# A change to a kernel

A Trainium2 kernel in raw Bass. Each change is traced through the code before it is run; then its result is given, and at the end why.

## The inputs

From the reference program:

~~~python
D_MODEL = 1024
BATCH = 1
SEQ = 256
DEPTH = 2
DEC_BATCH = 8
DEC_SEQ = 4
PAST_LEN = 2048
PAGE_SIZE = 128
N_A_LAYERS = DEPTH // 2
N_B_LAYERS = DEPTH - N_A_LAYERS
N_DENSE = (DEPTH + 1) // 2
N_MOE = DEPTH // 2
CONV_CH = D_MODEL
CONV_W = 31
HEAD_DIM = 64
N_HEADS = D_MODEL // HEAD_DIM
N_KV_HEADS = 4
GROUP = N_HEADS // N_KV_HEADS
WINDOW = 128
BLOCK = WINDOW
NUM_BUCKETS = 32
MAX_DISTANCE = 128
D_FF = 2816
N_EXPERTS = 8
TOP_K = 2
D_FF_EXPERT = 3584
EPS = 1e-6
kernel_name = 'yoco_conformer_swa_sink_moe_step'
_drawn_inputs = setup_inputs
def setup_inputs(seed: int = 0) -> dict:
    key = jax.random.key(seed)
    ks = iter(jax.random.split(key, 40))
    def nrm(shape, scale):
        return jax.random.normal(next(ks), shape, jnp.float32) * scale
    def gain(shape):
        return 1.0 + nrm(shape, 0.02)
    HD = N_HEADS * HEAD_DIM
    return {
        'x_prompt': nrm((BATCH, SEQ, D_MODEL), 1.0),
        'x_sample': nrm((DEC_BATCH, DEC_SEQ, D_MODEL), 1.0),
        'state_conv': nrm((N_A_LAYERS, DEC_BATCH, CONV_W - 1, CONV_CH), 0.5),
        'cache_k_win': nrm((DEC_BATCH, WINDOW, N_KV_HEADS, HEAD_DIM), 1.0),
        'cache_v_win': nrm((DEC_BATCH, WINDOW, N_KV_HEADS, HEAD_DIM), 1.0),
        'g_conv_norm': gain((N_A_LAYERS, D_MODEL)),
        'w_pw1': nrm((N_A_LAYERS, D_MODEL, 2 * CONV_CH), D_MODEL ** -0.5),
        'b_pw1': nrm((N_A_LAYERS, 2 * CONV_CH), 0.02),
        'w_dw': nrm((N_A_LAYERS, CONV_W, CONV_CH), CONV_W ** -0.5),
        'b_dw': nrm((N_A_LAYERS, CONV_CH), 0.02),
        'g_ln': gain((N_A_LAYERS, CONV_CH)),
        'b_ln': nrm((N_A_LAYERS, CONV_CH), 0.02),
        'w_pw2': nrm((N_A_LAYERS, CONV_CH, D_MODEL), CONV_CH ** -0.5),
        'b_pw2': nrm((N_A_LAYERS, D_MODEL), 0.02),
        'g_kv_norm': gain((D_MODEL,)),
        'w_kv': nrm((D_MODEL, 2 * N_KV_HEADS * HEAD_DIM), D_MODEL ** -0.5),
        'g_k_norm': gain((HEAD_DIM,)),
        'g_attn_norm': gain((N_B_LAYERS, D_MODEL)),
        'w_q': nrm((N_B_LAYERS, D_MODEL, HD), D_MODEL ** -0.5),
        'g_q_norm': gain((N_B_LAYERS, HEAD_DIM)),
        'sinks': nrm((N_B_LAYERS, N_HEADS), 1.0),
        'w_o': nrm((N_B_LAYERS, HD, D_MODEL), HD ** -0.5),
        'rel_bias': nrm((NUM_BUCKETS, N_HEADS), 0.5),
        'g_ffn_norm': gain((N_DENSE, D_MODEL)),
        'w_gate': nrm((N_DENSE, D_MODEL, D_FF), D_MODEL ** -0.5),
        'w_up': nrm((N_DENSE, D_MODEL, D_FF), D_MODEL ** -0.5),
        'w_down': nrm((N_DENSE, D_FF, D_MODEL), D_FF ** -0.5),
        'g_moe_norm': gain((N_MOE, D_MODEL)),
        'w_router': nrm((N_MOE, D_MODEL, N_EXPERTS), D_MODEL ** -0.5),
        'w_e_gate': nrm((N_MOE, N_EXPERTS, D_MODEL, D_FF_EXPERT), D_MODEL ** -0.5),
        'w_e_up': nrm((N_MOE, N_EXPERTS, D_MODEL, D_FF_EXPERT), D_MODEL ** -0.5),
        'w_e_down': nrm((N_MOE, N_EXPERTS, D_FF_EXPERT, D_MODEL), D_FF_EXPERT ** -0.5),
    }
def setup_inputs(seed=0):
    import zlib
    import numpy as np
    out = dict(_drawn_inputs(seed))
    spreads = {}
    factors = {'g_kv_norm': 8.09,
     'g_attn_norm': 27.073,
     'g_q_norm': 35.761,
     'sinks': 18.446,
     'g_ffn_norm': 3.633,
     'b_ln': 2.754,
     'g_moe_norm': 8.0}
    for name, (base, spread) in spreads.items():
        noise = np.random.default_rng([zlib.crc32(name.encode()), seed]).standard_normal(out[name].shape)
        drawn = base * np.exp(spread * noise) if base else spread * noise
        out[name] = __import__('jax').numpy.asarray(drawn.astype(out[name].dtype))
    for name, factor in factors.items():
        out[name] = (out[name] * factor).astype(out[name].dtype)
    return out
~~~

## The kernel

This version passes the check below. Parts that the changes do not touch are left out, as marked.

~~~python
from contextlib import ExitStack
import numpy as np
import concourse.bass as bass
from concourse import mybir
F32 = mybir.dt.float32
F32R = mybir.dt.float32r
I32 = mybir.dt.int32
ALU = mybir.AluOpType
ACT = mybir.ActivationFunctionType
AX = mybir.AxisListType
P = 128
D = 1024
KT_D = D // P
SEQ, NB, DS = 256, 8, 4
NS = NB * DS
T = SEQ + NS
TT = [(0, 128), (128, 128), (256, NS)]
CW = 31
HD, NH, NKV, GR = 64, 16, 4, 4
WIN = 128
# ... lines 21 to 30 left out
LAND, RING = 6, 4
RAW = 4
# ... lines 33 to 37 left out
PICKS_AT = 9
NOT_HERE = 4096.0
DVE_CHANNELS = [0, 2, 4, 6]
PE_CHANNELS = [1, 3, 5, 7]
# ... lines 42 to 47 stand in the diff
DOWN_UNITS = -(-KT_D * FH // BPU)
U_PW1 = 0
U_PW2 = U_PW1 + KT_D
U_GU = [U_PW2 + KT_D // 2, 0]
# ... lines 52 to 55 left out
U_V = U_K + 1
U_Q = U_V + 1
U_O = U_Q + KT_D // 2
DENSE = U_O + KT_D // 2
# ... lines 60 to 70 left out
for _name, _n in (("ident", P), ("mean_d", P), ("mean_head", P), ("ones", P), ("before", P),
                  ("iota", SLOTS), ("own_new", 4 * NS), ("tie", NE * NE), ("eps", 1)):
# ... lines 73 to 77 left out
def build(nc, io):
    with ExitStack() as ctx:
        def sb(name, shape, dt=F32, stack=ctx):
            return stack.enter_context(nc.sbuf_tensor(name, shape, dt))
        def sem(name):
            return ctx.enter_context(nc.semaphore(name))
        bank = [ctx.enter_context(nc.psum_tensor(f"bank{i}", [P, 512], F32)) for i in range(8)]
        STAT, MEAN = bank[7], bank[6]
        land = [sb(f"land{i}", [P, UNIT]) for i in range(LAND)]
        w_hi = [sb(f"w_hi{i}", [P, UNIT], F32R) for i in range(RING)]
        w_lo = [sb(f"w_lo{i}", [P, UNIT], F32R) for i in range(RING)]
# ... lines 89 to 94 left out
        sd, rr = stats[:, 0, :], stats[:, 1, :]
        raw = sb("raw", [P, RAW, T])
        g_q8 = sb("g_q8", [P, 1])
        phases = [0]
        def phase(*tensors):
            phases[0] += 1
            with ExitStack() as stack:
                return [sb(f"{n}_{phases[0]}", s, dt, stack) for n, s, dt in tensors]
        conv_mem = phase(("H_hi", [P, KT_D, T], F32R), ("H_lo", [P, KT_D, T], F32R),
                         ("gate_s", [P, 2, T], F32), ("Up", [P, KT_D, SEQ + CW - 1], F32),
                         ("Us", [P, KT_D, NB, DS + CW - 1], F32), ("C", [P, KT_D, T], F32),
                         ("win", [P, NB, DS, CW], F32), ("odd", [P, SEQ], F32), ("w_dw", [P, KT_D, CW], F32),
# ... lines 107 to 109 left out
        _, _, gate_f, A_hi, A_lo = phase(
            ("H_hi", [P, KT_D, T], F32R), ("H_lo", [P, KT_D, T], F32R), ("gate_f", [P, 2, T], F32),
            ("A_hi", [P, FH + 1, T], F32R), ("A_lo", [P, FH + 1, T], F32R))
        attn = [("H_hi", [P, KT_D, T], F32R), ("H_lo", [P, KT_D, T], F32R),
                ("Q", [P, KT_D, T], F32), ("K", [P, 2, T], F32), ("V", [P, 3, 256], F32),
                ("KC", [P, 2, NB, WIN + DS], F32), ("VC", [WIN, NB, 256], F32),
                ("small", [P, 2, 32], F32)]
        _, _, Q, K, V, KC, VC, small, G_hi, G_lo = phase(
            *attn, ("G_hi", [P, KT_D, T], F32R), ("G_lo", [P, KT_D, T], F32R))
        bias, S, pT, SS, bias_o = phase(
# ... lines 120 to 125 stand in the diff
        bias_n = small[:, 0, 28:28 + DS]
        r_tok = small[:, 1, 28:31]
        pTc = sq[:].rearrange("p a t -> p (a t)")[:, 0:512]
        pTn = stats[:].rearrange("p a t -> p (a t)")[0:NS, 0:512]
# ... lines 130 to 137 left out
        (d_hi0, d_hi1, d_lo0, d_lo1, oe_hi, oe_lo, pick, PT, tok, slot_row, back_row, empty_row, slot_gate, next_gate,
         slot_of, gate_of, lg, rt, cmp_, top, trips, xe_hi, xe_lo, xt, silu_g, he, _, heT_hi, heT_lo, y_tok1, y_tok2) = phase(
# ... lines 140 to 142 left out
        Hm, H_tok, zero_rows = phase(*moe, ("Hm", [P, KT_D, T], F32), ("H_tok", [P, 3, D], F32),
                                     ("zero_rows", [SLOTS, D], F32))[-3:]
        oe = phase(*moe[:4], ("oe", [SLOTS, D], F32))[-1]
# ... lines 146 to 150 left out
        def c(name):
            return con[:, CON[name][0]:CON[name][1]]
        ident = c("ident")
        router = vec[:, VEC["router"][0]:VEC["router"][1]].rearrange("p (k e) -> p k e", k=KT_D)
        landed = [sem(f"landed{i}") for i in range(LAND)]
        hi_done = sem("hi_done")
        split = sem("split")
        used = sem("used")
        d_hi_done = sem("d_hi_done")
        d_split = sem("d_split")
        d_used = sem("d_used")
        in_vec, in_con, in_rel, in_state = (sem(n) for n in ("in_vec", "in_con", "in_rel", "in_state"))
        in_x = [sem(f"in_x{i}") for i in range(4)]
        sq_first = [sem("sq_first_even"), sem("sq_first_odd")]
        sq_ready, sq_summed, sd_ready, rr_ready = (sem(n) for n in
                                                   ("sq_ready", "sq_summed", "sd_ready", "rr_ready"))
        sq_added = sem("sq_added")
        raw_ready, h_hi_ready = sem("raw_ready"), sem("h_hi_ready")
        h_ready = [sem("h_ready_even"), sem("h_ready_odd")]
        dve_seq = sem("dve_seq")
        rel_sum, rb_ready, rb_stored = sem("rel_sum"), sem("rb_ready"), sem("rb_stored")
        sig_ready, u_ready, up_zero = sem("sig_ready"), sem("u_ready"), sem("up_zero")
        diag_ready, diag_used, cp_ready = (sem(n) for n in ("diag_ready", "diag_used", "cp_ready"))
        in_dw, cs_ready = (sem(n) for n in ("in_dw", "cs_ready"))
        c_ready, mean_ready, xc_ready, ln_ready = (
            sem(n) for n in ("c_ready", "mean_ready", "xc_ready", "ln_ready"))
        pw2_done, x_conv = sem("pw2_done"), sem("x_conv")
        g_scaled, silu_ready, a_raw, a_hi_ready, a_ready = (
            sem(n) for n in ("g_scaled", "silu_ready", "a_raw", "a_hi_ready", "a_ready"))
        down_done, x_ffn = sem("down_done"), sem("x_ffn")
        kq_done, kq_sq, kq_ms, kq_sd, kq_ready = (
# ... lines 182 to 187 stand in the diff
            sem(n) for n in ("pT_done", "pT_ready", "pv_done", "o_hi_ready", "o_ready"))
        kq_copied = sem("kq_copied")
        qz_zero, kq_scaled, rt_done, rt_ready = (sem(n) for n in ("qz_zero", "kq_scaled", "rt_done", "rt_ready"))
        qz_ready, kc_ready, in_bias_s = sem("qz_ready"), sem("kc_ready"), sem("in_bias_s")
        wo_done, x_attn = sem("wo_done"), sem("x_attn")
        hm_ready, lg_done, lg_ready, htok_done, htok_ready, ex_ready, sel_ready, pos_done, route_ready = (
            sem(n) for n in ("hm_ready", "lg_done", "lg_ready", "htok_done", "htok_ready", "ex_ready",
                             "sel_ready", "pos_done", "route_ready"))
        h_stored, rt_inverse, htok_scaled, rows_placed, rows_ready, gates_ready, xt_ready, oe_hi_ready, zero_made, pick_zero, zero_stored, rows_seen, gate_kept = (
            sem(n) for n in ("h_stored", "rt_inverse", "htok_scaled", "rows_placed", "rows_ready", "gates_ready",
                             "xt_ready", "oe_hi_ready", "zero_made", "pick_zero",
                             "zero_stored", "rows_seen", "gate_kept"))
        P_ready, gathered, xe_hi_ready, xe_ready, PT_done, PT_ready = (
            sem(n) for n in ("P_ready", "gathered", "xe_hi_ready", "xe_ready", "PT_done", "PT_ready"))
        esilu_ready, he_ready, heT_done, heT_hi_ready, heT_ready = (
            sem(n) for n in ("esilu_ready", "he_ready", "heT_done", "heT_hi_ready", "heT_ready"))
        oe_ready, oe_lo_ready, y_done, y_added, y_placed, y_free, y_loaded, back_ready = (
            sem(n) for n in ("oe_ready", "oe_lo_ready", "y_done", "y_added", "y_placed", "y_free", "y_loaded", "back_ready"))
        stored, conv_stored, kv_stored = sem("stored"), sem("conv_stored"), sem("kv_stored")
        STEPS = [(0, 0), (0, 1), (1, 0), (1, 1), None, (2, 0), (2, 1), (3, 0), (3, 1)]
        TURNS = [0]
        for _step in STEPS:
            TURNS.append(TURNS[-1] + (2 if _step is None else _step[1] + 1))
        owner = [i for i in range(len(STEPS)) for _ in range(TURNS[i + 1] - TURNS[i])]
        OUT_STEPS = [i for i, _step in enumerate(STEPS) if _step is None or _step[0] % 2 == 1]
        FIRST_UNITS = [(0, 0), (0, 1), (1, 0), (1, 1)]
        def sample_out(rows, ng, i):
            return bank[6][rows, 256 * ng:256 * ng + 256].rearrange("p (b i g t) -> p i g b t", b=NB, i=2, g=GR)[:, i]
        def sample_rows(dst, rows, ng):
            return dst[rows, GR * ng:GR * ng + GR, SEQ:T].rearrange("p g (b t) -> p g b t", b=NB)
        def unit_read(n):
# ... lines 219 to 230 left out
            if n == U_K:
                return kq_done, 2
            if n == U_V:
                return v_done, 1
            if n < U_O:
                return kq_done, 2 + 2 * (n - U_Q) + 2
            return wo_done, 2 * (n - U_O) + 2
        USED_BEFORE = KT_D + 2 * (FH + DOWN_UNITS - 1)
        def added(q, k):
            return (KT_D - 2) * (q - 2) + k
        def square_home(q, k):
# ... lines 242 to 248 stand in the diff
                return P3[:, :, 0:w]
            return S[:, P_HOME[s], 0:GR * w].rearrange("p (g s) -> p g s", g=GR)
        def toeplitz(head, n_heads, rows, first, cols):
            per_head = P * RLEN
            return bass.AP(tensor=io["rel_rows"].tensor, offset=head * per_head + first,
                           ap=[[RLEN - 1, rows], [per_head, n_heads], [1, cols]])
# ... lines 255 to 258 left out
        def _(sp):
            for i in range(4):
                sp.dma_start(X[:, 2 * i:2 * i + 2, :], io["x"][:, 2 * i:2 * i + 2, :]).then_inc(in_x[i], 16)
            for n in range(DENSE):
# ... lines 263 to 268 left out
            def expert_pass(first_trip):
                with sp.Fori(0, NE) as e:
                    trip = sp.snap(first_trip + e)
                    for u in range(UPE):
                        ch, j = divmod(u, 3)
                        if u < LAND:
                            sp.wait_ge(split, DENSE - LAND + 1 + u)
                        if j < 2:
                            sp.wait_ge(split, trip * (2 * NCH) + (DENSE + 2 * (ch - 2) + j + 1))
                        else:
                            sp.wait_ge(d_split, trip * NCH + (ch + 1))
                        slot = (DENSE + u) % LAND
# ... lines 281 to 295 left out
        def _(pe):
# ... lines 297 to 317 left out
            def mean_of_sum(q):
# ... lines 319 to 321 left out
                pe.matmul(STAT[:, 0:T], c("mean_d"), sq[:, 1, :], start=False, stop=True).then_inc(sq_summed, 1)
# ... lines 323 to 394 left out
            for half in range(2):
# ... lines 396 to 412 left out
                for d in range(KT_D):
                    if KT_D * half + d >= 2:
                        pe.wait_ge(x_ffn, KT_D * half + d - 1)
                    for i in range(FH):
                        f = FH * half + i
                        unit, blk = divmod(FH * d + i, BPU)
# ... lines 419 to 428 left out
            for t in range(2):
# ... lines 430 to 433 left out
                last.then_inc(kq_done, 1)
                if t == 0:
                    mean_of_sum(3)
            def head_mean(i):
                pe.wait_ge(kq_sq, i + 1)
                if i >= 2:
                    pe.wait_ge(kq_sd, i - 1)
# ... lines 441 to 443 left out
            for i, (t0, nt) in enumerate(TT):
                for k in range(KT_D):
                    a = k * 256
                    last = mm3(bank[2 + i // 2][0:nt, 256 * (i % 2):256 * (i % 2) + 256],
                               H(k, t0, t0 + nt), (w_hi[U_V % RING][:, a:a + 256], w_lo[U_V % RING][:, a:a + 256]),
                               k == 0, k == KT_D - 1)
                if i < 2:
                    head_mean(i)
            last.then_inc(v_done, 1)
            pe.wait_ge(rr_ready, 4)
# ... lines 454 to 459 stand in the diff
                pe.wait_ge(kq_copied, t + 1 if t < 2 else max(2, t - 1))
                if t == 2:
                    pe.wait_ge(v_ready, 1)
                for k in range(KT_D):
                    if t == 0:
                        wait_h(4, k)
                    last = mm3(bank[t % 4][:, 0:T], wblock(n, KT_D * (t % 2) + k), G(k),
                               k == 0, k == KT_D - 1)
# ... lines 468 to 505 stand in the diff
                    for _ in range(FILL):
                        pe.matmul(bank[4][:, 0:256], ident, con[:, 0:256], start=True, stop=True)
                pe.wait_ge(pn_ready, s + 1)
                for m in range(TURNS[s], TURNS[s + 1]):
# ... lines 510 to 512 left out
                    for g in range(GR):
                        out = bank[4 + m % 2][:, P * g:P * g + P]
                        if STEPS[s] is None:
                            src = SS[:, g, 0:WIN] if kb == 0 else SS[:, g, WIN:WIN + NS]
                            last = pe.transpose(out if kb == 0 else out[0:NS, :], src, ident)
# ... lines 518 to 520 left out
            def attend(s):
                if STEPS[s] is None:
# ... lines 523 to 525 left out
                    for ng in range(2):
                        out = bank[6][:, 256 * ng:256 * ng + 256]
                        pe.matmul(out, V[0:NS, 2, P * ng:P * ng + P],
                                  pTn.rearrange("p (b n r) -> p b n r", b=NB, n=2)[:, :, ng, :], start=True, stop=False)
                        for b in range(NB):
                            a = 64 * b + 32 * ng
                            last = pe.matmul(out[:, 32 * b:32 * b + 32], VC[:, b, P * ng:P * ng + P],
                                             pTc[:, a:a + 32], start=False, stop=(b == NB - 1))
                    last.then_inc(pv_done, 1)
                    return
                n, b = STEPS[s]
# ... lines 537 to 539 left out
                for kb in range(b + 1):
                    m = TURNS[s] + kb
                    pe.wait_ge(pT_ready, m + 1)
                    last = pe.matmul(bank[6 + b][HD * i:HD * i + HD, :], V[:, kb, HD * n:HD * n + HD],
# ... lines 544 to 552 stand in the diff
                if s >= 1:
                    attend(s - 1)
                turn_probs(s)
            attend(len(STEPS) - 1)
            def squares_of(src):
                for i, (t0, nt) in enumerate(TT):
                    pe.matmul(STAT[0:nt, i:i + 1], src[:, t0:t0 + nt], c("mean_d")[:, 0:1], start=False, stop=False)
            def route_sums(k):
                pe.wait_ge(hm_ready, k + 1)
                if k == 0:
                    pe.wait_ge(pick_zero, 1)
                    pe.matmul(STAT[:, 0:32], ident, pick[:, 0, 0:32], start=True, stop=False)
# ... lines 565 to 569 left out
                for i, (t0, nt) in enumerate(TT):
                    last = pe.matmul(STAT[0:nt, 8 + NE * i:8 + NE * i + NE], Hm[:, k, t0:t0 + nt], router[:, k, :],
                                     start=False, stop=False)
                if k == KT_D - 1:
                    pe.matmul(STAT[:, 0:32], ident, pick[:, 0, 0:32], start=False, stop=True).then_inc(lg_done, 1)
# ... lines 575 to 582 left out
            for d in range(KT_D):
                n = U_O + d // 2
# ... lines 585 to 716 left out
        def _(act):
# ... lines 718 to 720 left out
            def hi_to(m):
                nonlocal n_hi
                while n_hi < min(m, DENSE):
                    n = n_hi
                    act.wait_ge(landed[n % LAND], 16 * (n // LAND + 1))
                    if n >= RING:
                        act.wait_ge(*unit_read(n - RING))
                    cols = DOWN_LAST * P if n in (U_DOWN[0] + DOWN_UNITS - 1, U_DOWN[1] + DOWN_UNITS - 1) else UNIT
                    act.copy(w_hi[n % RING][:, 0:cols], land[n % LAND][:, 0:cols]).then_inc(hi_done, 1)
                    n_hi += 1
            def square(q, src, k):
# ... lines 732 to 737 left out
                act.activation(dst, src[:, k, :], ACT.Square).then_inc(sq_ready, 1)
            def root(q):
                act.wait_ge(sq_summed, KT_D * (q + 1) if q < 2 else 2 * KT_D + q - 1)
                act.activation(sd[:], STAT[:, 0:T], ACT.Sqrt, bias=c("eps")).then_inc(sd_ready, 1)
            def h_hi(a, k, dst):
                m = h_number(a, k)
                act.wait_ge(raw_ready, m + 1)
                act.copy(dst[:, k, :], raw[:, m % RAW, :]).then_inc(h_hi_ready, 1)
# ... lines 746 to 762 left out
            def conv_out(m):
                act.wait_ge(diag_used, len(GROUPS) * (m + 1))
                act.activation(C[:, PE_CHANNELS[m], 0:SEQ], bank[4 + m % 2][:, 0:SEQ], ACT.Identity,
                               bias=v("b_dw", PE_CHANNELS[m])).then_inc(cp_ready, 1)
# ... lines 767 to 770 left out
            for j in range(KT_D):
# ... lines 772 to 775 left out
                act.activation(gate_s[:, j % 2, :], bank[2 * (j % 2) + 1][:, 0:T], ACT.Sigmoid,
                               bias=v("b_g", j)).then_inc(sig_ready, 1)
# ... lines 778 to 792 left out
            for k in range(KT_D):
# ... lines 794 to 796 left out
                act.activation(raw[:, m % RAW, :], C[:, k, :], ACT.Silu, bias=v("b_ln", k)).then_inc(raw_ready, 1)
# ... lines 798 to 804 left out
            hi_to(U_GU[0] + 3)
            root(2)
            hi_to(U_GU[0] + RING)
            act.wait_ge(conv_stored, 32)
            for half in range(2):
                for i in range(FH):
                    f = FH * half + i
                    hi_to(U_GU[half] + i + RING)
# ... lines 813 to 817 left out
                    act.copy(A_hi[:, f % (FH + 1), :], raw[:, f % RAW, :]).then_inc(a_hi_ready, 1)
                for d in range(KT_D):
                    hi_to(U_DOWN[half] + min(DOWN_UNITS, FH * d // BPU) + RING)
# ... lines 821 to 825 left out
                if half == 0:
                    hi_to(U_GU[1] + 3)
            root(3)
            act.dma_start(KC[:], io["kc"]).then_inc(in_kc, 16)
            act.dma_start(VC[:], io["vc"]).then_inc(in_vc, 16)
            hi_to(U_K + RING)
            def head_copy(i):
                act.wait_ge(kq_done, i + 1)
                act.copy(K[:, i, :] if i < 2 else Q[:, i - 2, :], bank[i if i < 2 else (i - 2) % 4][:, 0:T]).then_inc(kq_copied, 1)
            def head_square(i):
                src = K[:, i, :] if i < 2 else Q[:, i - 2, :]
                act.wait_ge(kq_scaled, i + 1)
                if i >= 2:
                    act.wait_ge(kq_ms, i - 1)
# ... lines 840 to 848 stand in the diff
            head_square(1)
            act.wait_ge(h_ready[0], 5 * KT_D // 2)
            act.wait_ge(h_ready[1], 5 * KT_D // 2)
            head_root(0)
# ... lines 853 to 855 left out
            act.copy(r_tok[0:NS, 2:3], bank[6][0:NS, 2:3]).then_inc(rt_ready, 1)
            act.wait_ge(rt_ready, 1)
            for i, (t0, nt) in enumerate(TT):
                last = act.activation(V[0:nt, i, :], bank[2 + i // 2][0:nt, 256 * (i % 2):256 * (i % 2) + 256],
# ... lines 860 to 865 stand in the diff
                    head_root(2 + t - 1)
# ... lines 867 to 875 stand in the diff
                act.wait_ge(nm_ready, s + 1)
                for g in range(GR):
                    if STEPS[s] is None:
                        part = SS[:, g, :]
                    else:
                        part = probs(s)[:, g, :]
# ... lines 882 to 891 stand in the diff
                    for ng in range(2):
                        for i in range(2):
                            rows = slice(HD * i, HD * i + HD)
                            last = act.copy(sample_rows(H_hi, rows, ng), sample_out(rows, ng, i))
                else:
                    n, b = STEPS[s]
                    ng = n // 2
# ... lines 899 to 905 stand in the diff
                    exps(s + 1)
                if s - 1 in OUT_STEPS:
                    o_hi(s - 1)
                for m in range(TURNS[s], TURNS[s + 1]):
                    act.wait_ge(pT_done, m + 1)
                    if m >= 2:
                        act.wait_ge(pv_done, owner[m - 2] + 1)
                    if STEPS[s] is not None:
                        act.copy(pT[:, m % 2, :], bank[4 + m % 2][:, :]).then_inc(pT_ready, 1)
                    elif m == TURNS[s]:
# ... lines 916 to 921 stand in the diff
                    for two in range(2):
                        for dst, first, cols in ((bias_c, P - 1, WIN), (bias_n, 2 * P - 1, DS)):
                            act.dma_start(dst[64 * two:64 * two + 64, :],
                                          bass.AP(tensor=io["rel_rows"].tensor, offset=first,
                                                  ap=[[per_head, NH], [RLEN - 1, DS], [1, cols]])).then_inc(in_bias_s, 16)
            o_hi(len(STEPS) - 1)
            def expert_hi(trip, ch, j):
                u = 3 * ch + j
                act.wait_ge(landed[(DENSE + u) % LAND], trip * (16 * UPE // LAND) + 16 * ((DENSE + u) // LAND + 1))
                if j < 2:
                    n = DENSE + 2 * ch + j
                    if n < DENSE + RING:
                        act.wait_ge(*unit_read(n - RING))
                    else:
                        act.wait_ge(used, trip * (2 * NCH) + USED_BEFORE + n - RING - DENSE + 1)
                    act.copy(w_hi[n % RING][:], land[(DENSE + u) % LAND][:]).then_inc(hi_done, 1)
                else:
                    act.wait_ge(d_used, trip * NCH + ch + 1)
                    act.copy(d_hi[ch % 2][:], land[(DENSE + u) % LAND][:]).then_inc(d_hi_done, 1)
# ... lines 941 to 960 left out
            act.activation(rt[:], STAT[:, 0:3], ACT.Sqrt, bias=c("eps")).then_inc(sd_ready, 1)
# ... lines 962 to 1025 left out
        def _(dve):
            count = [0]
            def seq(ins):
                count[0] += 1
                ins.then_inc(dve_seq, 1)
                dve.wait_ge(dve_seq, count[0])
            n_lo = 0
            def lo_to(m):
                nonlocal n_lo
                while n_lo < min(m, DENSE):
                    n = n_lo
                    cols = DOWN_LAST * P if n in (U_DOWN[0] + DOWN_UNITS - 1, U_DOWN[1] + DOWN_UNITS - 1) else UNIT
                    dve.wait_ge(hi_done, n + 1)
                    dve.tensor_tensor(w_lo[n % RING][:, 0:cols], land[n % LAND][:, 0:cols],
                                      w_hi[n % RING][:, 0:cols].bitcast(F32), ALU.subtract).then_inc(split, 1)
                    n_lo += 1
            def inverse_root(q):
                dve.wait_ge(sd_ready, q + 1)
                dve.reciprocal(rr[:], sd[:]).then_inc(rr_ready, 1)
# ... lines 1045 to 1050 left out
            def add_square(q, k):
# ... lines 1052 to 1054 left out
                dve.tensor_tensor(sq_sum[:], sq_sum[:], sq[:, k % 2, :], ALU.add).then_inc(sq_added, 1)
            def gained(a, gain, k):
                m = h_number(a, k)
                dve.wait_ge(h_ready[m % 2], m // 2 - 1)
                dve.tensor_scalar(raw[:, m % RAW, :], X[:, k, :], v(gain, k), None, ALU.mult).then_inc(raw_ready, 1)
# ... lines 1060 to 1082 left out
            def tap(j, w):
# ... lines 1084 to 1092 left out
                else:
                    dve.wait_ge(dve_seq, tap_done[w % 2])
                    ins = dve.scalar_tensor_tensor(out=acc, in0=x, scalar=w_dw[:, j, w:w + 1], in1=acc,
# ... lines 1096 to 1099 left out
                if w == CW - 1:
                    dve.wait_ge(dve_seq, count[0])
                    dve.tensor_tensor(C[:, j, 0:SEQ], C[:, j, 0:SEQ], odd[:], ALU.add).then_inc(c_ready, 1)
            def sample_conv(j):
# ... lines 1104 to 1111 left out
                dve.tensor_scalar(out, out, v("b_dw", j), None, ALU.add).then_inc(cs_ready, 1)
# ... lines 1113 to 1115 left out
            for j in range(KT_D):
# ... lines 1117 to 1123 left out
                dve.scalar_tensor_tensor(out=Up[:, j, CW - 1:CW - 1 + SEQ], in0=bank[2 * (j % 2)][:, 0:SEQ],
                                         scalar=v("b_a", j), in1=gate_s[:, j % 2, 0:SEQ],
                                         op0=ALU.add, op1=ALU.mult).then_inc(u_ready, 1)
# ... lines 1127 to 1152 left out
            for d in range(KT_D):
                dve.wait_ge(pw2_done, d + 1)
                dve.scalar_tensor_tensor(out=X[:, d, :], in0=bank[PW2_BANK[d]][:, 0:T], scalar=v("b_pw2", d),
                                         in1=X[:, d, :], op0=ALU.add, op1=ALU.add).then_inc(x_conv, 1)
# ... lines 1157 to 1168 left out
            for half in range(2):
                for i in range(FH):
# ... lines 1171 to 1176 left out
                    if i < FH - 1:
                        lo_to(U_GU[half] + i + RING)
# ... lines 1179 to 1184 left out
                    dve.tensor_tensor(raw[:, f % RAW, :], gate_f[:, f % 2, :], bank[2 * (f % 2) + 1][:, 0:T],
                                      ALU.mult).then_inc(a_raw, 1)
                for d in range(KT_D):
                    lo_to(U_DOWN[half] + min(DOWN_UNITS, FH * d // BPU) + RING)
# ... lines 1189 to 1191 left out
                    seq(dve.tensor_tensor(sd[:], bank[4 + d % 2][:, 0:T], rr[:], ALU.mult))
                    dve.tensor_tensor(X[:, d, :], sd[:], X[:, d, :], ALU.add).then_inc(x_ffn, 1)
# ... lines 1194 to 1203 left out
                if half == 0:
                    lo_to(U_GU[1] + 3)
            h_lo(4, KT_D - 1, G_hi, G_lo)
            inverse_root(3)
# ... lines 1208 to 1214 stand in the diff
            dve.wait_ge(h_ready[1], 5 * KT_D // 2)
            head_norm(0, K[:, 0, :], v("g_k"))
            head_norm(1, K[:, 1, :], v("g_k"))
            lo_to(U_V + RING)
            dve.wait_ge(in_kc, 16)
# ... lines 1220 to 1229 stand in the diff
                if STEPS[s] is None:
                    dve.wait_ge(in_bias_s, 64)
# ... lines 1232 to 1238 stand in the diff
                                                 bias_o[:, 2 * h:2 * h + 2].rearrange("p a b t -> p a (b t)"), ALU.add)
                    last.then_inc(s_ready, 1)
                    dve.wait_ge(s_ready, s + 1)
                    seq(dve.tensor_reduce(sm[:, 0:4], SS[:], AX.X, ALU.max))
                    seq(dve.tensor_scalar(sm[:, 0:4], sm[:, 0:4], v("sink_row"), None, ALU.max))
                    dve.tensor_scalar(sm[:, 4:8], sm[:, 0:4], -1.0, None, ALU.mult).then_inc(nm_ready, 1)
                    dve.wait_ge(nm_ready, s + 1)
                    dve.tensor_scalar(sm[:, 12:16], sm[:, 4:8], v("sink_row"), None, ALU.add).then_inc(es_arg, 1)
# ... lines 1247 to 1260 stand in the diff
                                      AX.X, ALU.max))
                seq(dve.tensor_tensor(sm[:, 0:4], sm[:, 0:4], v("sinks", GR * n, GR), ALU.max))
                dve.tensor_scalar(sm[:, 4:8], sm[:, 0:4], -1.0, None, ALU.mult).then_inc(nm_ready, 1)
                dve.tensor_tensor(sm[:, 12:16], v("sinks", GR * n, GR), sm[:, 0:4],
                                  ALU.subtract).then_inc(es_arg, 1)
            def normalise(s):
                sm = small[:, s % 2, :]
                dve.wait_ge(p_ready, s + 1)
                seq(dve.tensor_tensor(sm[:, 20:24], sm[:, 8:12], sm[:, 16:20], ALU.add))
                seq(dve.reciprocal(sm[:, 20:24], sm[:, 20:24]))
                for g in range(GR):
                    if STEPS[s] is None:
# ... lines 1273 to 1277 left out
            def o_lo(s):
                dve.wait_ge(o_hi_ready, OUT_STEPS.index(s) + 1)
                if STEPS[s] is None:
                    for ng in range(2):
                        for i in range(2):
                            rows = slice(HD * i, HD * i + HD)
                            last = dve.tensor_tensor(sample_rows(H_lo, rows, ng), sample_out(rows, ng, i),
                                                     sample_rows(H_hi, rows, ng).bitcast(F32), ALU.subtract)
                else:
                    n, b = STEPS[s]
                    ng = n // 2
                    last = dve.tensor_tensor(H_lo[:, GR * ng:GR * ng + GR, P * b:P * b + P],
                                             bank[6 + b][:, :].rearrange("p (g q) -> p g q", g=GR),
# ... lines 1291 to 1303 stand in the diff
            lo_to(DENSE)
            def expert_lo(trip, ch, j):
                n, slot = DENSE + 2 * ch + j, (DENSE + 3 * ch + j) % LAND
                dve.wait_ge(hi_done, trip * (2 * NCH) + n + 1)
                dve.tensor_tensor(w_lo[n % RING][:], land[slot][:], w_hi[n % RING][:].bitcast(F32),
# ... lines 1309 to 1313 left out
            seq(dve.tensor_reduce(top[:, 13:14], c("before"), AX.X, ALU.add))
            seq(dve.tensor_scalar(empty_row[:], top[:, 13:14], -1.0, float(T + P - 1), ALU.mult, ALU.add))
            for i, (t0, nt) in enumerate(TT):
                dve.tensor_scalar(tok[:, i, 0:1], top[:, 13:14], -1.0, float(t0 - 2 * T + P - 1), ALU.mult, ALU.add)
            for d in range(KT_D):
                dve.wait_ge(wo_done, d + 1)
                dve.tensor_tensor(X[:, d, :], bank[d % 4][:, 0:T], X[:, d, :], ALU.add).then_inc(x_attn, 1)
# ... lines 1321 to 1328 left out
            dve.reciprocal(rt[:], rt[:]).then_inc(rt_inverse, 1)
            dve.wait_ge(rt_inverse, 1)
            dve.wait_ge(lg_done, 1)
            seq(dve.tensor_tensor(LG, STAT[:, 8:8 + 3 * NE].rearrange("p (i e) -> p i e", i=3),
                                  rt[:].unsqueeze(2).to_broadcast([P, 3, NE]), ALU.mult))
            seq(dve.tensor_reduce(top[:, 0:3], LG, AX.X, ALU.max))
# ... lines 1335 to 1365 left out
            def slot_row_of(n, src):
                dve.wait_ge(rows_placed, n)
                dve.tensor_copy(next_gate[:], src[:, 1:2]).then_inc(gate_kept, 1)
                dve.tensor_scalar(slot_row[:], src[:, 0:1], 2.0 * T, empty_row[:, 0:1], ALU.add, ALU.min).then_inc(rows_ready, 1)
# ... lines 1370 to 1385 left out
            def add_back(k, src, done):
# ... lines 1387 to 1389 left out
                dve.tensor_tensor(X[:, k, :], src[:, 0:T], X[:, k, :], ALU.add).then_inc(y_added, 1)
# ... lines 1391 to 1460 left out
        def _(pool):
# ... lines 1462 to 1475 left out
            pool.dma_start(bass.AP(tensor=io["rel_rows"].tensor, offset=0,
                                   ap=[[per_head, NH], [RLEN, P], [1, RLEN]]),
                           rb[:].unsqueeze(1).to_broadcast([NH, P, RLEN])).then_inc(rb_stored, 16)
            pool.wait_ge(u_ready, KT_D)
            pool.dma_start(io["conv_p"], Up[:, :, SEQ:SEQ + CW - 1]).then_inc(conv_stored, 16)
# ... lines 1481 to 1488 left out
            pool.dma_start(io["v_s"][:, 0:WIN - DS, :].rearrange("b s n -> s b n"), io["vc"][DS:WIN, :, :]).then_inc(kv_stored, 16)
            pool.wait_ge(rr_ready, 4)
            for i in range(2 + KT_D):
                dst = K[:, i, :] if i < 2 else Q[:, i - 2, :]
                pool.wait_ge(kq_copied, i + 1)
                pool.tensor_tensor(dst, dst, rr[:], ALU.mult).then_inc(kq_scaled, 1)
            pool.wait_ge(kq_ready, 2 + KT_D)
            pool.memset(QZ, 0.0).then_inc(qz_zero, 1)
            pool.wait_ge(qz_zero, 1)
            for ng in range(2):
                for i in range(2):
                    rows = slice(HD * i, HD * i + HD)
# ... lines 1501 to 1503 left out
            last.then_inc(qz_ready, 1)
            pool.wait_ge(kc_ready, 1)
            pool.wait_ge(v_ready, 1)
            pool.dma_start(io["k_p"], K[:, :, P:2 * P]).then_inc(kv_stored, 16)
            pool.dma_start(io["k_s"], KC[:]).then_inc(kv_stored, 16)
            pool.dma_start(io["v_p"], V[:, 1, :]).then_inc(kv_stored, 16)
            pool.dma_start(bass.AP(tensor=io["v_s"].tensor, offset=(WIN - DS) * 256,
                                   ap=[[WIN * 256, NB], [256, DS], [1, 256]]), V[0:NS, 2, :]).then_inc(kv_stored, 16)
# ... lines 1512 to 1532 left out
            def add_rows(trip):
# ... lines 1534 to 1536 left out
                pool.indirect_dma_start(y_rows[:, :], bass.IndirectOffsetOnAxis(ap=back_row[:, 0:1], axis=0), oe[:], None,
                                        compute_op=ALU.add).then_inc(y_placed, 16)
# ... lines 1539 to 1551 left out
def _constants():
# ... lines 1553 to 1563 left out
    pair, seq_of_col = np.arange(4)[None, :, None], (np.arange(NS) // DS)[None, None, :]
# ... lines 1565 to 1605 left out
    for half in range(2):
# ... lines 1607 to 1651 left out
~~~

## The check

Each version is built for the chip and then run in the instruction-level simulator with its race detector on. The run must end, and the outputs must be finite and agree with the reference within bounds. A version can fail by a data race, a semaphore race, a deadlock, NaN or inf, wrong values, a read of memory that it has not written, or a refusal by the build. The simulator fills memory that was never written with NaN and refuses most reads of bytes that still belong to an earlier tile. The race detector takes semaphore waits and drains, with what follows from them, as order. Queue order serves between TensorE's matmuls and transposes, except in the row-tile case below; on another engine it does not order a compute instruction's write after an earlier compute instruction's read, whatever the distance. It also counts as data races, when nothing orders them, two engines on one PSUM bank and 32-partition quadrant, reads included; two matmuls from different row tiles of one tiling mode into one bank and quadrant; and two Pool instructions in which different Q7 cores both read or both write the same 16 partitions, the cores being counted from each operand's start partition. A wait on an engine's compute instruction covers its earlier compute instructions. Most reads of SBUF or PSUM bytes last written under another tensor's name are refused, padding included.

## Change 1, to the kernel above

~~~diff
--- before.py
+++ after.py
@@ -42,6 +42,7 @@
 CONV_BEHIND = {3: 0, 5: 1, 7: 2}
 TAPS_BEHIND = [9, 3, 3, 33, 3, 33, 3]
 TAPS = 8
+FIRST_SCORES_AT = 5
 FILL = 5
 PW2_BANK = [0, 1, 2, 3, 4, 5, 2, 3]
 GROUPS = [range(a, min(a + TAPS, CW)) for a in range(0, CW, TAPS)]
@@ -120,6 +121,7 @@
             *attn, ("bias", [P, 2, GR, 2 * P], F32), ("S", [P, 2, GR * 2 * P], F32),
             ("pT", [P, 2, 512], F32), ("SS", [P, 4, WIN + NS], F32), ("bias_o", [P, 4, NB, DS], F32))[8:]
         P3 = phase(("H_hi", [P, KT_D, T], F32R), ("heads_done", [P, GR, T], F32), ("P3", [P, GR, T], F32))[2]
+        bias_first = phase(("heads_done", [P, GR, T], F32), ("bias_first", [P, GR, T], F32))[1][:, :, 0:2 * P]
         raw_flat = raw[:].rearrange("p a t -> p (a t)")
         QZ = raw_flat[:, 0:16 * 64].rearrange("p (n b r) -> p n b r", n=2, b=NB)
         bias_c = raw_flat[:, 1024:1024 + WIN]
@@ -182,6 +184,7 @@
             sem(n) for n in ("kq_done", "kq_sq", "kq_ms", "kq_sd", "kq_ready"))
         v_done, v_ready, in_kc, in_vc = sem("v_done"), sem("v_ready"), sem("in_kc"), sem("in_vc")
         in_bias = [sem("in_bias0"), sem("in_bias1")]
+        in_bias_first = sem("in_bias_first")
         sc_done, s_ready, nm_ready, es_arg, p_ready, pn_ready = (
             sem(n) for n in ("sc_done", "s_ready", "nm_ready", "es_arg", "p_ready", "pn_ready"))
         pT_done, pT_ready, pv_done, o_hi_ready, o_ready = (
@@ -242,7 +245,13 @@
             return raw[:, k % 4, :] if q == 1 and k % 4 >= 2 else sq[:, k % 2, :]
         def h_number(a, k):
             return KT_D * a + k if a < 3 else 3 * KT_D + 2 * k + (a - 3)
-        P_HOME = [0, 1, 2, 0, None, 1, 2, 0, 1]
+        P_HOME = [2, 0, 1, 2, None, 0, 1, 2, 0]
+        def score_bank(s, h):
+            return STAT if s == 0 else bank[2 * ((s + 1) % 2) + h]
+        def bias_of(n):
+            return bias_first if n == 0 else bias[:, n % 2]
+        def root_home(i):
+            return sd[:] if i == 1 + KT_D else raw[:, 2 + i % 2, :]
         def probs(s):
             w = (STEPS[s][1] + 1) * P
             if P_HOME[s] == 2:
@@ -454,6 +463,37 @@
             for i, (t0, nt) in enumerate(TT):
                 last = pe.matmul(bank[6][0:nt, i:i + 1], rr[:, t0:t0 + nt], c("mean_head")[:, 0:1], start=True, stop=True)
             last.then_inc(rt_done, 1)
+            def scores(s):
+                if s >= 2:
+                    pe.wait_ge(s_ready, s - 1)
+                if s == 4:
+                    pe.wait_ge(kq_ready, 2 + KT_D)
+                if STEPS[s] is None:
+                    pe.wait_ge(qz_ready, 1)
+                    for b in range(NB):
+                        pair, half = divmod(b, 2)
+                        at = (WIN + NS) * (pair % 2)
+                        out = score_bank(s, pair // 2)[64 * half:64 * half + 64, :]
+                        for ng in range(2):
+                            pe.matmul(out[:, at:at + WIN], QZ[:, ng, b, :], KC[:, ng, b, 0:WIN],
+                                      start=(ng == 0), stop=(ng == 1))
+                        for ng in range(2):
+                            last = pe.matmul(out[:, at + WIN:at + WIN + NS], QZ[:, ng, b, :], K[:, ng, SEQ:T],
+                                             start=(ng == 0), stop=(ng == 1))
+                    last.then_inc(sc_done, 1)
+                    return
+                n, b = STEPS[s]
+                ng, i = divmod(n, 2)
+                rows = slice(HD * i, HD * i + HD)
+                for g in range(GR):
+                    q = Q[rows, GR * ng + g, P * b:P * b + P]
+                    if b == 0:
+                        last = pe.matmul(score_bank(s, 0)[:, P * g:P * g + P], q, K[rows, ng, 0:P],
+                                         start=True, stop=True)
+                    else:
+                        last = pe.matmul(score_bank(s, g // 2)[:, 2 * P * (g % 2):2 * P * (g % 2) + 2 * P],
+                                         q, K[rows, ng, 0:2 * P], start=True, stop=True)
+                last.then_inc(sc_done, 1)
             for t in range(KT_D):
                 n = U_Q + t // 2
                 pe.wait_ge(split, n + 1)
@@ -468,38 +508,12 @@
                 last.then_inc(kq_done, 1)
                 if t >= 1:
                     head_mean(2 + t - 1)
+                if t == FIRST_SCORES_AT:
+                    pe.wait_ge(kq_ready, 2 + GR)
+                    scores(0)
+            pe.wait_ge(kq_copied, 2 + 6)
+            scores(1)
             head_mean(2 + KT_D - 1)
-            def scores(s):
-                if s >= 2:
-                    pe.wait_ge(s_ready, s - 1)
-                if s == 4:
-                    pe.wait_ge(kq_ready, 2 + KT_D)
-                if STEPS[s] is None:
-                    pe.wait_ge(qz_ready, 1)
-                    for b in range(NB):
-                        pair, half = divmod(b, 2)
-                        at = (WIN + NS) * (pair % 2)
-                        out = bank[2 * (s % 2) + pair // 2][64 * half:64 * half + 64, :]
-                        for ng in range(2):
-                            pe.matmul(out[:, at:at + WIN], QZ[:, ng, b, :], KC[:, ng, b, 0:WIN],
-                                      start=(ng == 0), stop=(ng == 1))
-                        for ng in range(2):
-                            last = pe.matmul(out[:, at + WIN:at + WIN + NS], QZ[:, ng, b, :], K[:, ng, SEQ:T],
-                                             start=(ng == 0), stop=(ng == 1))
-                    last.then_inc(sc_done, 1)
-                    return
-                n, b = STEPS[s]
-                ng, i = divmod(n, 2)
-                rows = slice(HD * i, HD * i + HD)
-                for g in range(GR):
-                    q = Q[rows, GR * ng + g, P * b:P * b + P]
-                    if b == 0:
-                        last = pe.matmul(bank[2 * (s % 2)][:, P * g:P * g + P], q, K[rows, ng, 0:P],
-                                         start=True, stop=True)
-                    else:
-                        last = pe.matmul(bank[2 * (s % 2) + g // 2][:, 2 * P * (g % 2):2 * P * (g % 2) + 2 * P],
-                                         q, K[rows, ng, 0:2 * P], start=True, stop=True)
-                last.then_inc(sc_done, 1)
             def turn_probs(s):
                 if s == 0:
                     pe.wait_ge(kq_sd, 2 + KT_D)
@@ -544,9 +558,6 @@
                                      pT[:, m % 2, :], start=(kb == 0), stop=(kb == b))
                 last.then_inc(pv_done, 1)
             pe.wait_ge(kq_copied, 2 + KT_D)
-            pe.wait_ge(kq_ready, 2 + GR)
-            scores(0)
-            scores(1)
             for s in range(len(STEPS)):
                 if s + 2 < len(STEPS):
                     scores(s + 2)
@@ -840,9 +851,9 @@
                 act.activation(sq[:, i % 2, :], src, ACT.Square).then_inc(kq_sq, 1)
             def head_root(i):
                 act.wait_ge(kq_ms, i + 1)
-                if i >= 2:
+                if 2 <= i < 1 + KT_D:
                     act.wait_ge(kq_ready, i - 1)
-                act.activation(raw[:, 2 + i % 2, :], bank[4 + i % 2][:, 0:T], ACT.Sqrt, bias=c("eps")).then_inc(kq_sd, 1)
+                act.activation(root_home(i), bank[4 + i % 2][:, 0:T], ACT.Sqrt, bias=c("eps")).then_inc(kq_sd, 1)
             head_copy(0)
             head_copy(1)
             head_square(0)
@@ -860,6 +871,9 @@
                                       ACT.Identity, scale=r_tok[0:nt, i:i + 1])
             last.then_inc(v_ready, 1)
             hi_to(U_V + RING)
+            act.wait_ge(v_done, 1)
+            act.wait_ge(rb_stored, 16)
+            act.dma_start(bias_first, toeplitz(0, GR, P, P - 1, 2 * P)).then_inc(in_bias_first, 16)
             for t in range(KT_D):
                 head_copy(2 + t)
                 if t >= 1:
@@ -867,9 +881,9 @@
                 head_square(2 + t)
                 if t < KT_D - 2:
                     hi_to(U_Q + t // 2 + RING)
-            act.wait_ge(rb_stored, 16)
-            for n in range(2):
-                act.dma_start(bias[:, n], toeplitz(GR * n, GR, P, P - 1, 2 * P)).then_inc(in_bias[n], 16)
+            act.wait_ge(kq_done, 2 + KT_D)
+            for n in (1, 2):
+                act.dma_start(bias_of(n), toeplitz(GR * n, GR, P, P - 1, 2 * P)).then_inc(in_bias[n % 2], 16)
             head_root(2 + KT_D - 1)
             def exps(s):
                 sm = small[:, s % 2, :]
@@ -882,10 +896,9 @@
                     act.activation(part, part, ACT.Exp, bias=sm[:, 4 + g:5 + g], accum_out=sm[:, 8 + g:9 + g])
                 act.wait_ge(es_arg, s + 1)
                 act.activation(sm[:, 16:20], sm[:, 12:16], ACT.Exp).then_inc(p_ready, 1)
-                if STEPS[s] in ((0, 1), (1, 1)):
-                    n = STEPS[s][0]
+                if STEPS[s] == (1, 1):
                     act.wait_ge(s_ready, s + 1)
-                    act.dma_start(bias[:, n], toeplitz(GR * (n + 2), GR, P, P - 1, 2 * P)).then_inc(in_bias[n], 16)
+                    act.dma_start(bias_of(3), toeplitz(GR * 3, GR, P, P - 1, 2 * P)).then_inc(in_bias[1], 16)
             def o_hi(s):
                 act.wait_ge(pv_done, s + 1)
                 if STEPS[s] is None:
@@ -899,7 +912,6 @@
                     last = act.copy(H_hi[:, GR * ng:GR * ng + GR, P * b:P * b + P],
                                     bank[6 + b][:, :].rearrange("p (g q) -> p g q", g=GR))
                 last.then_inc(o_hi_ready, 1)
-            hi_to(DENSE)
             exps(0)
             for s in range(len(STEPS)):
                 if s + 1 < len(STEPS):
@@ -916,6 +928,8 @@
                         act.copy(pTc, bank[4 + m % 2][:, :]).then_inc(pT_ready, 1)
                     else:
                         act.copy(pTn, bank[4 + m % 2][0:NS, :]).then_inc(pT_ready, 1)
+                if s in (1, 2):
+                    hi_to(U_O + s + 2)
                 if s == 0:
                     act.wait_ge(kq_ready, 2 + KT_D)
                     per_head = P * RLEN
@@ -1208,7 +1222,7 @@
             lo_to(U_K + RING)
             def head_norm(i, out, gain):
                 dve.wait_ge(kq_sd, i + 1)
-                seq(dve.reciprocal(raw[:, i % 2, :], raw[:, 2 + i % 2, :]))
+                seq(dve.reciprocal(raw[:, i % 2, :], root_home(i)))
                 dve.scalar_tensor_tensor(out=out, in0=out, scalar=gain, in1=raw[:, i % 2, :],
                                          op0=ALU.mult, op1=ALU.mult).then_inc(kq_ready, 1)
             dve.wait_ge(h_ready[0], 5 * KT_D // 2)
@@ -1220,10 +1234,6 @@
             dve.wait_ge(kq_ready, 2)
             dve.tensor_copy(KC[:, :, :, WIN:WIN + DS],
                             K[:, :, SEQ:T].rearrange("p n (b t) -> p n b t", b=NB)).then_inc(kc_ready, 1)
-            for t in range(KT_D - 1):
-                head_norm(2 + t, Q[:, t, :], g_q8[:])
-                if t < KT_D - 2:
-                    lo_to(U_Q + t // 2 + RING)
             def soft_args(s):
                 sm = small[:, s % 2, :]
                 dve.wait_ge(sc_done, s + 1)
@@ -1232,7 +1242,7 @@
                     own = c("own_new").rearrange("p (a b t) -> p a b t", a=4, b=NB)
                     seq(dve.tensor_tensor(bias_o[:], own, bias_n.unsqueeze(1).unsqueeze(1).to_broadcast([P, 4, NB, DS]), ALU.add))
                     for h in range(2):
-                        src = bank[2 * (s % 2) + h][:, 0:2 * (WIN + NS)].rearrange("p (a s) -> p a s", a=2)
+                        src = score_bank(s, h)[:, 0:2 * (WIN + NS)].rearrange("p (a s) -> p a s", a=2)
                         dve.tensor_tensor(SS[:, 2 * h:2 * h + 2, 0:WIN], src[:, :, 0:WIN],
                                           bias_c.unsqueeze(1).to_broadcast([P, 2, WIN]), ALU.add)
                         last = dve.tensor_tensor(SS[:, 2 * h:2 * h + 2, WIN:WIN + NS], src[:, :, WIN:WIN + NS],
@@ -1247,14 +1257,17 @@
                     return
                 n, b = STEPS[s]
                 w = (b + 1) * P
-                dve.wait_ge(in_bias[n % 2], 16 * (n // 2 + 1))
+                if n == 0:
+                    dve.wait_ge(in_bias_first, 16)
+                else:
+                    dve.wait_ge(in_bias[n % 2], 16 if n < 3 else 32)
                 if P_HOME[s] in P_HOME[:s]:
                     dve.wait_ge(pT_done, TURNS[max(q for q in range(s) if P_HOME[q] == P_HOME[s]) + 1])
                 for h in range(b + 1):
                     gs = GR // (b + 1)
                     last = dve.tensor_tensor(probs(s)[:, gs * h:gs * h + gs, :],
-                                             bank[2 * (s % 2) + h][:, :].rearrange("p (g s) -> p g s", g=gs),
-                                             bias[:, n % 2, gs * h:gs * h + gs, 2 * P - w:2 * P], ALU.add)
+                                             score_bank(s, h)[:, :].rearrange("p (g s) -> p g s", g=gs),
+                                             bias_of(n)[:, gs * h:gs * h + gs, 2 * P - w:2 * P], ALU.add)
                 last.then_inc(s_ready, 1)
                 dve.wait_ge(s_ready, s + 1)
                 seq(dve.tensor_reduce(sm[:, 0:4], probs(s),
@@ -1291,13 +1304,24 @@
                                              H_hi[:, GR * ng:GR * ng + GR, P * b:P * b + P].bitcast(F32),
                                              ALU.subtract)
                 last.then_inc(o_ready, 1)
-            soft_args(0)
+            for t in range(KT_D - 1):
+                head_norm(2 + t, Q[:, t, :], g_q8[:])
+                if t == 0:
+                    lo_to(U_Q + RING)
+                if t == FIRST_SCORES_AT - 2:
+                    dve.wait_ge(v_done, 1)
+                    soft_args(0)
+            dve.wait_ge(kq_done, 2 + KT_D)
             for s in range(len(STEPS)):
                 if s + 1 < len(STEPS):
                     soft_args(s + 1)
                 normalise(s)
-                if s == 0:
+                if s == 1:
                     head_norm(2 + KT_D - 1, Q[:, KT_D - 1, :], g_q8[:])
+                if s == 5:
+                    lo_to(U_O + 1)
+                if s == 8:
+                    lo_to(U_O + 2)
                 if s - 1 in OUT_STEPS:
                     o_lo(s - 1)
             o_lo(len(STEPS) - 1)
~~~

### Trace

1. Hunks in order.
 - `FIRST_SCORES_AT = 5`. `bias_first` lies one `[P,GR,T]` past the phase base.
 - New semaphore `in_bias_first`.
 - `P_HOME` becomes `[2,0,1,2,None,0,1,2,0]`. `score_bank` puts step 0 in STAT (bank 7) and swaps the bank pairs of the rest. `bias_of` and `root_home` are new; head 9's root goes to `sd`.
 - PE: `scores` is defined earlier; `scores(0)` runs inside the Q loop at t=5, `scores(1)` after it and before `head_mean(9)`.
 - ACT: `head_root(9)` loses its `kq_ready` wait. The `bias_first` DMA comes before the Q loop, the DMAs for n=1,2 after it, n=3 after step 3's scores are added. `hi_to(DENSE)` is split over s=1,2.
 - DVE: `soft_args(0)` moves into the head loop at t=3, `head_norm(9)` to s=1, and the `lo_to` calls are thinned.

2. `bias_first` bytes. The phase base holds `H_hi` (8T floats), then `H_lo`. `bias_first` is therefore `H_hi[4:8]`, columns 0:256. Could the K or V projection still be reading them? `act.wait_ge(v_done, 1)` precedes the DMA, and the last V matmul follows every K and V matmul on PE. The ACT writes and Pool reads of `H_hi` precede PE through `h_ready`. DVE reads after `in_bias_first` 16, under the same name. Later ACT overwrites: `sample_rows` touches columns 256:288 only; `o_hi(7)` and `o_hi(8)` write columns 0:128 and 128:256 long after s=1, the last n=0 step. PE then finds all of `H_hi[4:8]` rewritten under its own name.

3. `P3` is `H_lo[4:8]`, now written at s=0. DVE's `dve.wait_ge(v_done, 1)` stands before `soft_args(0)`, and the Q projections read `G(k)`. P3 is used at s=0,3,7. s=3 waits `pT_done` >= TURNS[1]=1; s=7 waits TURNS[4]. `o_lo(4)` touches columns 256:288. `o_lo(7)` overwrites columns 0:128 after `o_hi_ready`, which follows `pv_done` 8, so PE has turned P3. `o_lo(8)` fills 128:256. No stale name remains for the output projection.

4. S and `bias` overlay `G_hi`/`G_lo`. Do they start before the Q loop ends? S is first written in `soft_args(1)`, behind `dve.wait_ge(kq_done, 2 + KT_D)` = 10. The n=1,2 DMAs wait for the same count. The s=0 work uses neither S nor `bias`. Reuse of S: s=5 waits TURNS[2] (s=1), s=6 TURNS[3], s=8 TURNS[6].

5. Bias counts. n=1 is `in_bias[1]` at 16, n=2 `in_bias[0]` at 16, n=3 `in_bias[1]` at 32. The code waits `16 if n < 3 else 32`. n=3 is issued at exps(3) after `s_ready` 4, by which time DVE has met 16 and finished both n=1 reads. The two increments cannot mix, and n=3 does not overwrite live data.

6. PSUM. STAT's previous reader is ACT `root(3)`; PE passed `rr_ready` 4, which follows `sd_ready` 4. Its four b=0 blocks are 4×128 columns, each with start=True and no accumulation afterwards. DVE reads STAT after `sc_done` 1, and the next printed STAT writer is in the routing phase. `scores(1)` uses banks 0,1, last holding t=4,5: `kq_copied` 8 covers these copies. s=2 uses bank 2, s=3 banks 0,1, s=4 banks 2,3, s=5 bank 0, s=6 banks 2,3. The wait for `kq_copied` 10 frees banks 2,3 before `scores(2)`. `scores(s)` waits `s_ready` s-1, the completion of s-2, the previous user of its pair; s=1 has no earlier score user. The same wait separates the row tiles (i=0 at s=1, i=1 at s=3, in bank 0), which matters because the Trainium skill's PSUM page makes different row tiles in one bank a collision.

7. Does the t=5 wait close a cycle? PE needs `kq_ready` 6, so head_norm(5) at DVE t=3. It needs `kq_sd` 6, from ACT `head_root(5)` at t=4, needing `kq_ms` 6 (PE t=4) and `kq_ready` 4. PE's `head_mean(6)` at t=5 needs `kq_sq` 7, ACT's t=4 square, and `kq_sd` 5. None needs `sc_done`. DVE stops in `soft_args(0)` only after giving `kq_ready` 6, and its bias DMA was issued before ACT's loop. Meanwhile ACT t=6 needs `kq_ready` 6 for `head_root(7)`; t=7's `head_root(8)` needs 7, given after `soft_args(0)`. The chain moves.

8. Moved `head_norm(9)`. ACT at the end of s=0 waits `kq_ready` 10, now given at DVE s=1 after `soft_args(2)` and `normalise(1)`. Does `normalise(1)` need ACT past that wait? It needs `p_ready` 2, from `exps(1)`, which ACT runs at the start of s=0. `soft_args(2)` needs `sc_done` 3, and PE issues `scores(2)` at s=0 on `s_ready` 1 alone. ACT's pT copy for m=0 needs `pn_ready` 1, given at DVE s=0. PE's `scores(4)` wait for 10 comes at s=2. No cycle.

9. `sd` for head 9 with no `kq_ready` wait. Last reader: DVE `reciprocal(rr, sd)` giving `rr_ready` 4. ACT is after it through `kq_scaled`, since Pool waits `rr_ready` 4. `head_norm(9)` reads `sd` on `kq_sd` 10; `pTn` overwrites it at step 4, after ACT's own `kq_ready` 10. Pool's QZ memset and the `bias_c` DMA, which share `raw`, also wait 10. Reuse of `raw[:, i % 2]` two heads apart has a `seq` wait between.

10. Weights. DVE t=0 `lo_to(U_Q + RING)` is U_O, so all four Q units are split; ACT makes those hi parts by t=0 on `v_done`. hi for U_O and U_O+1 is made in the loop, U_O+2 at s=1 and U_O+3 at s=2, reaching DENSE. Each waits `unit_read(n - RING)`, at most `kq_done` 10. DVE's s=5 and s=8 calls and the last `lo_to(DENSE)` find hi ready. Landing U_O+3 reuses U_Q+1's slot, already split.

11. Operands. The new reads are DVE on one PSUM and one SBUF tensor, as the skill's one-PSUM-input rule allows. The new phase adds no space beyond the overlaid region.

12. Every suspicion closed. The riskiest access is step 0's early P3 write over live `H_lo`, closed by `dve.wait_ge(v_done, 1)`; next is the `kq_ready` 10 wait, closed by `exps(1)` coming first. Lines left out leave a small remainder. A pass is expected.

Verdict before the run: it passes the check (chance of passing: 88 in 100).

### Result

The version passed the check. It also gave the right result on a Trainium2 chip.

## Why change 1 passed

A near version deadlocked:

~~~text
DeadlockException: Deadlock detected!
simulate(): machine quiescent with 17 timeline(s) still parked — deadlock:
  core 0 I-4087: parked on SemWait { wait: SyncWait { sync_type: semaphore, id: 107, ant_name: Some("split"), wait_mode: sem_ge_imm, wait_value: Some(52), wait_reg: None }, receive_overhead_ns: 12 }
  core 0 I-6236: parked on SemWait { wait: SyncWait { sync_type: semaphore, id: 156, ant_name: Some("kq_done"), wait_mode: sem_ge_imm, wait_value: Some(9), wait_reg: None }, receive_overhead_ns: 8 }
[cut]
~~~

From that version to this one:

~~~diff
--- before.py
+++ after.py
@@ -1307,4 +1307,6 @@
             for t in range(KT_D - 1):
                 head_norm(2 + t, Q[:, t, :], g_q8[:])
+                if t == 0:
+                    lo_to(U_Q + RING)
                 if t == FIRST_SCORES_AT - 2:
                     dve.wait_ge(v_done, 1)
~~~

The easiest place to break was the weight split, because the change moves DVE's Q-head loop and thins its `lo_to` calls.

PE waits `split` at `n + 1` for `n = U_Q + t // 2`. Before the loop DVE has run only `lo_to(U_V + RING)`. As `U_Q = U_V + 1` and RING is 4, that splits units up to `U_Q + 2`. Trips t=6 and t=7 need `U_Q + 3`, which only `lo_to(U_Q + RING)` at t=0 supplies inside the loop. ACT makes its hi part at t=0, once `v_done` has freed the slot.

The near version lacks those two lines, and its message fits. A wait for `split` 52 is unit 51, so `U_Q` is 48 and `split` stands at 51; this is likely PE at t=6. `kq_done` 9 is likely ACT in `head_copy(8)`, also t=6. By the code DVE would then stand in `head_norm(7)`, waiting for `kq_sd` 8, which ACT gives after that copy. The next `lo_to` lies beyond the loop, so the three wait in a ring; DVE's line is not among those printed.

The rule comes from the code and the message: a semaphore wait needs an increment that does not itself depend on the waiter getting past that wait.

The trace in hindsight. The forecast was right. Step 10 decided it: "all four Q units are split", with the hi parts made "by t=0 on `v_done`". That holds, but the step never names PE's `split` wait at t=6, and step 7's search for a cycle omits it. Step 12 ranks the P3 write and the `kq_ready` 10 wait as riskiest; the near run shows that the split was at least as fragile.

One overstatement is in step 8: "on `s_ready` 1 alone". `scores(2)` also stands behind PE's `pe.wait_ge(kq_copied, 2 + KT_D)`, 10, which step 6 does count; the conclusion holds.

Step 6 is false in two places. The next printed writer of STAT is not in the routing phase: `attend` writes `bank[6 + b]`, and for b=1 that is bank 7, first at s=1. That write is safe, because `attend(1)` waits for `pT_ready` 2, which follows DVE's `normalise(1)` and so its read of STAT in `soft_args(0)`. For s=2 the previous user of the bank pair is the Q projection and not step 0; the `kq_copied` 10 wait, which step 6 names, covers it.

The run settles the doubts about cycles and about stale names. The left-out lines of `turn_probs` and `head_mean` were not needed. The chip's right result is a separate run.

To carry over. When a loop that also prepares weight units is moved or its preparing calls are thinned, count the highest unit each consumer trip waits for against the units prepared before the producer next blocks on that consumer.
